# A change to a kernel

A Trainium2 kernel in Tile. Each change is traced through the code before it is run; then its result is given, and at the end why.

## The inputs

From the reference program:

~~~python
D_MODEL = 1024
BATCH = 1
SEQ = 512
DEPTH = 1
HEAD_DIM = 64
N_ATTN_HEADS = 8
ATTN_WIDTH = N_ATTN_HEADS * HEAD_DIM
DILATED_BRANCHES = ((128, 1), (512, 4), (2048, 16))
N_SSD_HEADS = 4
SSD_HEAD_DIM = 64
SSD_WIDTH = N_SSD_HEADS * SSD_HEAD_DIM
SSD_GROUPS = 2
SSD_STATE = 128
CONV_WIDTH = 4
SSD_CHUNK = 128
CONV_CH = SSD_WIDTH + 2 * SSD_GROUPS * SSD_STATE
N_MEM_HEADS = 4
MEM_WIDTH = N_MEM_HEADS * HEAD_DIM
N_MEM = 256
MIX_WIDTH = ATTN_WIDTH + SSD_WIDTH + MEM_WIDTH
N_IN_COLS = 3 * ATTN_WIDTH + SSD_WIDTH + CONV_CH + N_SSD_HEADS + MEM_WIDTH
N_BUCKETS = 32
MAX_DISTANCE = 2048
N_EXPERTS = 16
N_EXPERT_GROUPS = 4
EXPERTS_PER_GROUP = N_EXPERTS // N_EXPERT_GROUPS
TOP_K = 2
D_EXPERT = 1024
ALPHA = (2 * DEPTH) ** 0.25
BETA = (8 * DEPTH) ** -0.25
LN_EPS = 1e-5
RMS_EPS = 1e-5
kernel_name = 'hybrid_dilated_ssd_memory_moe'
~~~

The reference program's inputs, by name, type and shape:

~~~text
x: float32 [1, 512, 1024]
mem: float32 [1, 256, 1024]
w_in: float32 [1, 1024, 2820]
w_out: float32 [1, 1024, 1024]
rel_bias: float32 [32, 8]
conv_w: float32 [1, 4, 768]
conv_b: float32 [1, 768]
dt_bias: float32 [1, 4]
a_log: float32 [1, 4]
d_skip: float32 [1, 4]
ssd_norm_w: float32 [1, 256]
w_mem_kv: float32 [1, 1024, 512]
mem_bias: float32 [1, 4, 256]
ln1_g: float32 [1, 1024]
ln1_b: float32 [1, 1024]
ln2_g: float32 [1, 1024]
ln2_b: float32 [1, 1024]
w_router: float32 [1024, 16]
b_router: float32 [16]
w_gate: float32 [1, 16, 1024, 1024]
w_up: float32 [1, 16, 1024, 1024]
w_down: float32 [1, 16, 1024, 1024]
~~~

## The kernel

This version passes the check below. Parts that the changes do not touch are left out, as marked.

~~~python
import math
from contextlib import ExitStack, nullcontext
import concourse.bass as bass
import concourse.tile as tile
from concourse import mybir
from concourse.masks import make_identity
from concourse._compat import with_exitstack
F32 = mybir.dt.float32
F32R = mybir.dt.float32r
BF16 = mybir.dt.bfloat16
I32 = mybir.dt.int32
U32 = mybir.dt.uint32
AF = mybir.ActivationFunctionType
OP = mybir.AluOpType
AX = mybir.AxisListType
# ... lines 16 to 23 left out
        self.rows, self.groups, self.slots = rows, groups, rows * groups
        self.tiles = 128 // rows
# ... lines 26 to 29 left out
HEAVY, LIGHT = Kind(32, 3), Kind(64, 1)
# ... lines 31 to 37 left out
class Plan:
# ... lines 39 to 41 left out
    def add(self, eng, cost, emit, deps=(), use=(), prio=0.0, lag=0.12, wait=0.0):
        self.ops.append((eng, cost, emit, [d for d in deps if d is not None], use, prio, lag, wait))
        return len(self.ops) - 1
    def run(self):
# ... lines 46 to 52 left out
        while pending:
            best = None
            for i in pending:
                eng, cost, emit, deps, use, prio, lag, wait = self.ops[i]
# ... lines 57 to 67 left out
            eng, cost, emit, deps, use, prio, lag, _ = self.ops[i]
# ... lines 69 to 80 left out
def kernel_body(ctx, tc, x, mem, w_in, w_out, rel_bias, conv_w, conv_b, dt_bias, a_log, d_skip,
# ... lines 82 to 84 left out
    V, S, G, T = nc.vector, nc.scalar, nc.gpsimd, nc.tensor
# ... lines 86 to 89 left out
    NR, NR2, NR3, NR4, NQ = 8, 4, 3, 4, 6
    cst = ctx.enter_context(tc.tile_pool(name="cst", bufs=1))
    raws = ctx.enter_context(tc.tile_pool(name="raws", bufs=NR))
    his = ctx.enter_context(tc.tile_pool(name="his", bufs=4))
    los = ctx.enter_context(tc.tile_pool(name="los", bufs=4))
    rawm = ctx.enter_context(tc.tile_pool(name="rawm", bufs=NR2))
# ... lines 96 to 98 left out
    dram = ctx.enter_context(tc.tile_pool(name="dram", bufs=1, space=DRAM))
    banks = [pp]
    def bank(tag):
        if banks[0] is None:
            return mis("ps_g")
        return pp.tile([128, 512], F32, name=tag, tag=tag)
# ... lines 105 to 110 left out
    def bcast(ap_row, n, name, pool=cst, tag=None):
        t = pool.tile([128, n], F32, name=name, tag=tag or name)[:, :n]
        nc.gpsimd.dma_start(t, bass.AP(tensor=ap_row.tensor, offset=ap_row.offset, ap=[[0, 128], [1, n]]))
        return t
# ... lines 115 to 118 left out
    i16 = cst.tile([128, 16], F32)
    G.iota(i16, pattern=[[1, 16]], base=0, channel_multiplier=0, allow_small_or_imprecise_dtypes=True)
# ... lines 121 to 135 left out
    oneb = cst.tile([128, 128], BF16)
    G.memset(oneb, 1.0)
    NJ = -(-512 // HEAVY.slots)
    tie = cst.tile([128, 16], F32)
    G.iota(tie, pattern=[[-1, 16]], base=15, channel_multiplier=0, allow_small_or_imprecise_dtypes=True)
# ... lines 141 to 153 left out
        r = raws.tile([128, 1040], F32, name="raw")
# ... lines 155 to 182 left out
    xbuf = dram.tile([512, 1024], F32)
    es1 = ExitStack()
    esk = ExitStack()
    mixt = [rawm.tile([128, 1024], F32, name="raw").rearrange("p (a n) -> p a n", a=2) for _ in range(4)]
# ... lines 187 to 228 left out
        T.matmul(p, ah, bh, start=first, stop=False, skip_group_check=True)
        T.matmul(p, ah, bl, start=False, stop=False, skip_group_check=True)
        T.matmul(p, al, bh, start=False, stop=last, skip_group_check=True)
# ... lines 232 to 240 left out
    blks = [raws.tile([128, 1040], F32, name="raw") for _ in range(2)]
# ... lines 242 to 261 left out
    add = plan.add
    came, got = [], {}
# ... lines 264 to 266 left out
    def moved(key, tag, n, what, prio, cost=0.107):
        src, hi, lo, dst, deps = what
        def tr(i):
# ... lines 270 to 285 left out
        got[key] = [None, None]
# ... lines 287 to 290 left out
        b = add("DVE", 0.05 + n * 0.00106, lambda: V.tensor_sub(part(1, los, "lo"), v, got[key][0].bitcast(F32)), [a],
                [("hl", key)], prio, 0.2)
        return [a, b]
    def mem_kv(k, cost):
        w, kk = (k, 0) if k < 2 else (k // 2 + 1, k % 2)
        def mm(i, b):
            h, l = got["w", w]
            c = slice(b * 128, (b + 1) * 128)
            o = a2[i][:, b * 256:(b + 1) * 256]
            if i == 0:
                mm3(o, h[:, kk, c], l[:, kk, c], mh[:, k, :], ml[:, k, :], k == 0 and b == 0, k == 7)
            else:
                mm3(o, mh[:, k, c], ml[:, k, c], h[:, kk, 256:], l[:, kk, 256:], k == 0 and b == 0, k == 7)
# ... lines 304 to 375 left out
        def f(b, p):
            t = xbc[:, j, :]
            S.activation(t, p, AF.Identity, bias=cb[:, j:j + 1], scale=cw[:, 3, j:j + 1])
            for w in range(3):
                d = 3 - w
                V.scalar_tensor_tensor(t[:, d:], p[:, :512 - d], cw[:, w, j:j + 1], t[:, d:], op0=OP.mult, op1=OP.add)
# ... lines 382 to 402 left out
        nc.gpsimd.dma_start(mb, bass.AP(tensor=mem_bias.tensor, offset=mem_bias[0, h].offset, ap=[[0, 128], [1, 256]]))
# ... lines 404 to 429 left out
        r = raws.tile([128, 1040], F32, name="raw").rearrange("p (k f) -> p k f", k=4)
# ... lines 431 to 454 left out
    pw1 = es2.enter_context(tc.tile_pool(name="pw1", bufs=1, reuse_waits="tile"))
# ... lines 456 to 488 left out
    V.tensor_tensor(nx, nx, flat, op=OP.max)
    S.activation(u, nx, AF.Exp, scale=-1.0)
    V.tensor_scalar(zz, u, 2.0, None, op0=OP.add)
# ... lines 492 to 497 left out
    V.scalar_tensor_tensor(pl, pl, 1.0, zz, op0=OP.add, op1=OP.mult)
    V.tensor_scalar(dt, flat, 0.0, None, op0=OP.max)
    V.scalar_tensor_tensor(dt, pl, 2.0, dt, op0=OP.mult, op1=OP.add)
# ... lines 501 to 506 left out
    pc = bank('sc')
    T.matmul(pc[:, 0:16], tri, adf, start=True, stop=True)
    T.matmul(pc[:, 16:32], ones, adf, start=True, stop=True)
    cs = pw1.tile([128, 32], F32)
# ... lines 511 to 521 left out
    for c in range(4):
# ... lines 523 to 547 left out
        py = bank('av')
# ... lines 549 to 581 left out
        V.scalar_tensor_tensor(yy, yy, r, nrw, op0=OP.mult, op1=OP.mult)
        po = bank('tr')
# ... lines 584 to 604 left out
    at = es3.enter_context(tc.tile_pool(name="at", bufs=2, reuse_waits="tile"))
# ... lines 606 to 608 left out
    add, got = plan.add, {}
    def load(key, src, shape, prio):
        return add("SP", 0.1, lambda: got.__setitem__(("raw", key), stage(src, shape)), (), [("raw", key)], prio, 3.0)
    def parts_of(key, src, shape, prio, deps=(), pool=False, loaded=False):
# ... lines 613 to 620 left out
        return a, add(*(("Pool", 2.3) if pool else ("DVE", 1.11)), lambda: (G if pool else V).tensor_sub(part(los, "lo", F32R), got["raw", key], got["hi", key].bitcast(F32)),
                      [a], [("raw", key), ("hi", key), ("lo", key)], prio)
    def proj(key, c0, prio, deps=()):
# ... lines 624 to 626 left out
        def mm(k):
            if k == 0:
                got["pj", key] = bank("pj")
            mm3(got["pj", key], got["hi", key][:, k], got["lo", key][:, k], xh[:, k, :], xl[:, k, :], k == 0, k == 7)
# ... lines 631 to 634 left out
        if (tag, key) not in got:
# ... lines 636 to 638 left out
        key = f"q{hp}"
# ... lines 640 to 645 left out
            b = add("DVE", 0.6, lambda z=z: V.scalar_tensor_tensor(
                A()[own(1 - z), z], p()[own(z)], 0.125, A()[own(z), z].bitcast(F32), op0=OP.mult, op1=OP.subtract),
                [a], [("pj", key), ("A", hp)], prio)
            QK.setdefault((hp, z), []).extend([a, b])
    def keys(hp, prio):
        key = f"k{hp}"
# ... lines 652 to 657 left out
            b = add("DVE", 0.6, lambda z=z: V.tensor_sub(Lk()[own(z)], p()[own(z)], B()[own(z), z].bitcast(F32)), [a],
                    [("pj", key), ("B", hp), ("Lk", hp)], prio)
            c = add("Pool", 1.9, lambda z=z: G.tensor_copy(B()[own(1 - z), z], B()[own(z), z].bitcast(F32)), [a], [("B", hp)], prio)
# ... lines 661 to 663 left out
    def head(h, p1, p2):
# ... lines 665 to 692 left out
            g = add("DVE", 0.06, lambda key=key: V.tensor_scalar(got["mx", key], got["mx", key], -1.0, None, op0=OP.mult), [m],
                    [M], p1)
# ... lines 695 to 701 left out
        for i in range(4):
# ... lines 703 to 717 left out
            def high(key=key, i=i, n=n):
                got["h", key] = at.tile([128, n], F32R, name=f"pa_h{i}")
                S.activation(got["h", key], got["tr", key][:, :n], AF.Copy)
            def low(key=key, i=i, n=n):
                got["l", key] = at.tile([128, n], F32R, name=f"pa_l{i}")
                V.tensor_sub(got["l", key], got["tr", key][:, :n], got["h", key].bitcast(F32))
            def value(key=key, i=i):
                if i == 0:
                    got["av", h] = bank("av")
                weighted(pv(), slice(i * 128, 512), VV[:, i], h, got["h", key], got["l", key], i == 0, False)
            H_, L_ = (f"h{i}", h), (f"l{i}", h)
            a = add("ACT", 0.1 + n / 1280, high, [t], [("tr", key), H_], p2)
            b = add("DVE", 0.07 + n / 960, low, [a], [("tr", key), H_, L_], p2)
            w = add("PE", 2 * n / 2400, value, [b, start], [av, H_, L_], p2)
            if i == 0:
                start = w
            ends.append(w)
# ... lines 735 to 738 left out
        folded[h] = add("DVE", 0.6, lambda: V.tensor_add(mixT[hp][own(z)], pv()[own(z)], got["pv", h][own(z)]), [f],
                        [av, ("pv", h)], p2)
# ... lines 741 to 743 left out
    def mix(k, prio, deps, pool=False):
        a = add("ACT", 0.55, lambda: S.activation(mixh[:, k, :], mixT[k], AF.Copy), deps, (), prio)
        mixed[k] = add(*(("Pool", 1.2) if pool else ("DVE", 0.6)), lambda: (G if pool else V).tensor_sub(mixl[:, k, :], mixT[k], mixh[:, k, :].bitcast(F32)), [a], (), prio)
    wo, begun, third, loads = {}, {}, {}, {}
    def project(a, b, wo, ks):
        c = slice(b * 128, (b + 1) * 128)
# ... lines 750 to 771 left out
    for b in range(4):
        d = [proj_last if b < 2 else scored]
        for k in (4, 5, 6, 7, 0, 1, 2):
            key = f"wo{k // 2}"
            def fill(b=b, k=k, key=key):
                if k == 4:
                    begun[b] = bank("pj" if b < 2 else "sc")
                wo[k // 2] = got["hi", key], got["lo", key]
                project(begun[b], b, wo, [k])
            d = [add("PE", 0.64, fill, [*d, halves_of[k // 2][1], mixed[k]],
                     [("hi", key), ("lo", key), ("pj" if b < 2 else "sc", f"o{b}")], 100.0 + 10.0 * k + b)]
        third[b] = add("PE", 0.64, lambda b=b: project(begun[b], b, wo, [3]), [*d, halves_of[1][1], mixed[3]],
                       [("hi", "wo1"), ("lo", "wo1"), ("pj" if b < 2 else "sc", f"o{b}")], 90.0)
    second = {k2: parts_of(f"wp{k2}", None, (2, 512), 97.0, (), loaded=True) for k2 in (2, 3, 0)}
    with tc.manual_schedule(engines=MAN | {mybir.EngineType.PE, mybir.EngineType.Pool}):
# ... lines 787 to 789 left out
    px = ctx.enter_context(tc.tile_pool(name="px", bufs=1, side="right", reuse_waits="tile"))
    c1 = px.tile([128, 4, 1024], BF16)
    c2 = px.tile([128, 4, 1024], BF16)
    c3 = px.tile([128, 4, 1024], BF16)
    P = px.tile([128, 4, 2 * HEAVY.groups * 128], BF16)
    G.memset(P, 0.0)
    pos1 = px.tile([128, 4, 2], F32)
    base = px.tile([128, 4, 16], F32)
    lims = px.tile([128, 4, 16], F32)
# ... lines 799 to 801 left out
    meta = px.tile([128, 4, 16, 5], BF16)
    sel = px.tile([128, 4, 16], BF16)
    first = px.tile([128, 4, 16], F32)
    gs = px.tile([128, 4, 2], F32)
    for i in range(2):
        G.tensor_copy(meta[:, :, :, i], tokc[:, i])
    pxt = ctx.enter_context(tc.tile_pool(name="pxt", bufs=1, side="right", reuse_waits="tile"))
    es5 = ExitStack()
    po = es5.enter_context(tc.tile_pool(name="po", bufs=1, side="right", reuse_waits="tile"))
    pr1 = es5.enter_context(tc.tile_pool(name="pr1", bufs=1, side="right", reuse_waits="tile"))
# ... lines 812 to 833 stand in the diff
        r = res[b][:, n * 512:(n + 1) * 512]
        V.scalar_tensor_tensor(r, r, ALPHA, p, op0=OP.mult, op1=OP.add)
    def moments(b, n):
        V.bn_stats(stats[:, b, n, :], res[b][:, n * 512:(n + 1) * 512])
    def chain(eng, prio, deps, steps, use=()):
        d = list(deps)
        for cost, step in steps:
            d = [add(eng, cost, step, d, use, prio)]
        return d[0]
    def logit(b, n, prio, deps):
        key = ("lg", b, n)
        r = res[b][:, n * 512:(n + 1) * 512]
        def turn():
            got[key] = bank("tr")
# ... lines 848 to 852 left out
        def product():
            for k in range(4):
                T.matmul(lg[:, b * 16:(b + 1) * 16], got["rT", key][:, k, :], wg[:, 4 * n + k, :], start=not lgs,
                         stop=n == 1 and k == 3, skip_group_check=True)
                lgs.append(k)
        t = add("PE", 0.43, turn, deps, [("tr", key)], prio)
        c = add("ACT", 0.5, copy, [t], [("tr", key), ("rT", key)], prio)
        return t, add("PE", 0.86, product, [c], [("rT", key)], prio)
    lgs, summed, scaled = [], {}, {}
    def half(b, n, deps, prio, mprio, lprio, use):
        r = add("DVE", 0.65, lambda: residual(b, n, got["o", b, n]), deps, use, prio)
        m = add("DVE", 0.62, lambda: moments(b, n), [r], (), mprio)
        return m, logit(b, n, lprio, [r])
    def lane(b, deps, prio):
        d = deps
        def mm(k):
            if k == 4:
                got["o", b, 1] = bank("pj")
            project(got["o", b, 1], b, wo2, [k])
        for k in (4, 5, 6, 7, 0, 1, 2, 3):
            key = f"wp{k // 2}"
            d = [add("PE", 0.64, lambda k=k: mm(k), [*d, second[k // 2][1]], [("hi", key), ("lo", key), ("pj", f"l{b}")],
# ... lines 875 to 885 left out
        def shift():
            V.tensor_scalar(v()[:, 1:2].bitcast(I32), v()[:, 0:1].bitcast(I32), 1, None, op0=OP.logical_shift_right)
            V.tensor_scalar(v()[:, 3:4], v()[:, 0:1], 0.5, None, op0=OP.mult)
        steps = [(0.1, open_), (0.12, eps), (0.12, shift),
                 (0.06, lambda: V.tensor_scalar(v()[:, 2:3].bitcast(I32), v()[:, 1:2].bitcast(I32), -1.0,
# ... lines 891 to 895 left out
        steps.append((0.06, lambda: V.tensor_mul(q()[:, 3:4], q()[:, 2:3], v()[:, 2:3])))
        r = chain("DVE", 130.0 + b, [m, summed[b]], steps, [Q, W])
        t0, l0 = logits[b]
        s = chain("DVE", 130.0 + b, [r, l, l0], [
# ... lines 900 to 903 left out
    def bulk(b, q, v, deps, Q, W):
        ends, t = [], {}
        for n in range(2):
            c = slice(n * 512, (n + 1) * 512)
            r = res[b][:, c]
            pr, key, use = 300.0 + 10 * b + n, ("left", b, n), [("left", (b, n))]
            def low(c=c, r=r, key=key):
                got[key] = p2.tile([128, 512], F32, name="left")
                V.tensor_sub(got[key], r, c1[:, b, c])
            a = add("ACT", 0.7, lambda r=r: S.activation(r, r, AF.Identity, bias=q()[:, 3:4], scale=v()[:, 2:3]), deps, [Q, W], 200.0 + b)
            normed[b, n] = a
            h = add("ACT", 0.55, lambda c=c, r=r: S.activation(c1[:, b, c], r, AF.Copy), [a], (), pr)
            lw = add("DVE", 0.6, low, [h], use, pr, 0.12, 0.3)
            m = add("ACT", 0.55, lambda c=c, key=key: S.activation(c2[:, b, c], got[key], AF.Copy), [lw], use, pr)
            add("DVE", 0.6, lambda c=c, key=key: V.tensor_sub(c3[:, b, c], got[key], c2[:, b, c]), [m], use, pr, 0.12, 0.3)
# ... lines 919 to 926 stand in the diff
        s, t = sc[:, bs], {}
        s2 = s.rearrange("p a (g b) -> p a g b", b=2)
        pair = lambda x: x.rearrange("p a (g b) -> p a g b", b=2)
        ia = i16[:, None, :].to_broadcast([128, n, 16])
        def new():
            for name, z in (("sq", 4), ("t8a", 8), ("t8b", 8), ("t4a", 4), ("t4b", 4), ("ms", 16)):
                t[name] = tl(name, z)
            t["i8"] = p2.tile([128, n, 8], U32, name="i8")
            V.tensor_reduce(t["sq"][:, :, 0], s, axis=AX.X, op=OP.max)
        q = lambda i: t["sq"][:, :, i:i + 1]
        d = chain("DVE", prio, deps, [(0.1, new), (0.1, lambda: V.tensor_sub(s, s, q(0).to_broadcast([128, n, 16])))])
# ... lines 938 to 945 left out
        def group():
            for z in range(n):
                V.scalar_tensor_tensor(t["t4a"][:, z], t["t4b"][:, z], t["sq"][:, z, 1:2], k4t, op0=OP.is_equal, op1=OP.mult)
        def members():
            for z in range(n):
                V.scalar_tensor_tensor(t["ms"][:, z], k16[:, z], t["sq"][:, z, 2:3], s[:, z], op0=OP.is_equal, op1=OP.mult)
# ... lines 952 to 957 left out
        d = chain("DVE", prio, [d], [
            (0.15, first2), (0.15, then2),
            (0.07, lambda: V.tensor_tensor(t["t4b"], t["t4b"], t["t4a"], op=OP.max)),
            (0.08, lambda: V.tensor_reduce(t["sq"][:, :, 1], t["t4b"], axis=AX.X, op=OP.max)),
            (0.15, group),
            (0.08, lambda: V.tensor_reduce(t["sq"][:, :, 2], t["t4a"], axis=AX.X, op=OP.max)),
            (0.2, members),
            (0.15, best), (0.15, where),
            (0.07, lambda: V.tensor_copy(t["sq"][:, :, 0:2], t["i8"][:, :, 0:2])),
            (0.1, lambda: V.tensor_tensor(first[:, bs], ia, q(0).to_broadcast([128, n, 16]), op=OP.is_equal)),
            (0.1, lambda: V.tensor_tensor(sel[:, bs], ia, q(1).to_broadcast([128, n, 16]), op=OP.is_equal)),
            (0.1, lambda: V.tensor_tensor(sel[:, bs], sel[:, bs], first[:, bs], op=OP.add))])
        def count():
            for b in range(b0, b0 + n):
                T.matmul(pp1[:, b * 16:(b + 1) * 16], trib, sel[:, b, :], start=b == 0, stop=True, skip_group_check=True)
                if b < 3:
                    T.matmul(pp1[:, 64 + b * 16:80 + b * 16], oneb, sel[:, b, :], start=False, stop=True, skip_group_check=True)
        E = slice(0, 2)
        before = []
        if b0 == 0:
            before = [(0.1, lambda: V.tensor_mul(lims[:, bs, E], lims[:, bs, E], sel[:, bs, E]))]
        elif b0 == 3:
            before = [(0.1, lambda: V.tensor_mul(lims[:, 3, E], lims[:, 3, E], sel[:, 3, E]))]
        w = chain("DVE", prio, [d], before) if before else None
        c = add("PE", 0.12 + 0.03 * n, count, [d, *list(selected.values())[-1:]], (), mprio)
# ... lines 983 to 986 left out
        elif b0 == 2:
            steps = [(0.1, step) for step in reach2(pp1, E)] + [(0.1, lambda: V.tensor_mul(lims[:, 2, E], lims[:, 2, E], sel[:, 2, E]))]
        d = chain("DVE", prio, [c, w], steps + [(0.1, step) for step in found(pp1, bs, E, pos1)])
        def put(b):
            g = slice(*in_reach(HEAVY, b))
            pat = HEAVY.view((fwd if b < 2 else rev)[HEAVY])[:, 0, g, 0]
            for z in range(2):
                V.tensor_scalar(P32[:, b, z, g], pat, pos1[:, b, z:z + 1], None, op0=OP.is_equal)
        for b in range(b0, b0 + n):
            put_at[b] = add("DVE", 0.5, lambda b=b: put(b), [d], (), prio)
        if b0 == 2:
            chain("DVE", prio + 0.5, [d], [(0.1, lambda: reach3(pp1, E))])
# ... lines 999 to 1015 left out
    selected, put_at, normed, left_to, used = {}, {}, {}, {}, {}
    def before(kinds, z):
        return sum(k.groups * 128 for k in kinds[:z]), sum(k.slots for k in kinds[:z])
    def place(b, pos, kinds, z, reach=None, row=True):
        kind, n = kinds[z], before(kinds, z)[0]
        g = [0, kind.groups]
        if reach and kind is HEAVY:
            g = [0, reach // 32] if b < 2 else [3 - reach // 32, 3]
        pat = (fwd if b < 2 or not row else rev)[kind]
# ... lines 1025 to 1035 stand in the diff
            return pool.tile([128, 1040], F32, name="hi" if pool is his else "lo")[:, :1024]
        return (loopw if pool == "loopw" else pool).tile([128, 1040 if pool is raws else 1024], F32, name="raw")[:, :1024]
    def block(w, e, k, cols=slice(0, 1024)):
        if isinstance(e, int):
            return w[0, e][k * 128:(k + 1) * 128, cols]
        return w[0].rearrange("e d f -> (e d) f")[bass.ds(e * 1024 + k * 128, 128), cols]
    def wload(w, k, rows=None):
        r = slot(rows is not None)
        if rows is None:
            nc.sync.dma_start(r, block(*w, k))
        else:
            nc.gpsimd.indirect_dma_start(out=r, out_offset=None, in_=w,
                                         in_offset=bass.IndirectOffsetOnAxis(ap=rows[:, k:k + 1], axis=0))
# ... lines 1049 to 1053 left out
    def picked(kinds, o, b, whole=False):
        parts = [(0, kinds)] if len(set(kinds)) == 1 else [(z, kinds[z:z + 1]) for z in range(len(kinds))]
        for z, ks in parts:
# ... lines 1057 to 1060 left out
            if kind is HEAVY:
                r = slice(0, 3) if whole else slice(*in_reach(kind, b))
                yield oz.rearrange("p (e g s) -> p e g s", e=ne, g=3)[:, :, r], i[:, :, r, 0]
            else:
                r = slice(*in_reach(kind, b))
                yield oz.rearrange("p (e s) -> p e s", e=ne)[:, :, r], i[:, :, 0, 0, r]
    def gather(kinds, whole=False):
        n = before(kinds, len(kinds))[1]
        p = [bank("pj").rearrange("p (k n) -> p k n", k=2) for i in range(4)]
        for k in range(8):
            fresh = k % 2 == 0
            for b in range(4):
                for src in (c1, c2, c3):
                    for o, i in picked(kinds, p[k // 2][:, k % 2], b, whole):
                        T.matmul(o, src[:, b, k * 128:(k + 1) * 128], i, start=fresh, stop=b == 3 and src is c3,
                                 skip_group_check=True)
# ... lines 1077 to 1080 left out
    def scaled_x(src, k, n):
        if k % 2 == 0:
            S.activation(X[:, k, :n], src, AF.Identity, bias=bT[:, k:k + 1], scale=gT[:, k:k + 1])
        else:
            V.tensor_scalar(X[:, k, :n], src, gT[:, k:k + 1], bT[:, k:k + 1], op0=OP.mult, op1=OP.add)
    def targets(kinds, row):
        p = bank("pj")
        of = [z for z, kind in enumerate(kinds) for _ in range(kind.groups)]
        m = len(of)
        v = P[:, :, :m * 128].rearrange("p b (m r) -> p b m r", m=m)
        for i in range(m):
            for b in range(4):
                T.matmul(p[:, 8 * i:8 * i + 5], v[:, b, i], row(b, of[i]), start=b == 0 and i == 0, stop=b == 3,
                         skip_group_check=True)
        t = pxt.tile([128, 6, 6], F32, name="it", bufs=4)[:, :m]
        idx = pxt.tile([128, 6], I32, name="idx", bufs=4)
        gt = pxt.tile([128, 6], F32, name="gt", bufs=4)
        V.tensor_copy(t[:, :, :5], p[:, :8 * m].rearrange("p (e c) -> p e c", e=m)[:, :, :5])
        V.tensor_scalar(t[:, :, 5], t[:, :, 1], 0.0, 100000.0, op0=OP.is_equal, op1=OP.mult)
        V.tensor_add(t[:, :, 0], t[:, :, 0], t[:, :, 1])
        for kind in dict.fromkeys(kinds):
            c = [i for i in range(m) if kinds[of[i]] is kind]
            c = slice(c[0], c[-1] + 1)
            V.tensor_scalar(t[:, c, 0], t[:, c, 0], float(kind.tiles), chunk_of[kind], op0=OP.mult, op1=OP.add)
        V.tensor_tensor(idx[:, :m], t[:, :, 5], t[:, :, 0], op=OP.add)
        V.tensor_reduce(gt[:, :m], t[:, :, 2:5], axis=AX.X, op=OP.add)
# ... lines 1107 to 1110 left out
    add("X", 0.0, lambda: wo2.__setitem__(1, (got["hi", "wp1"], got["lo", "wp1"])), [second[1][1]])
# ... lines 1112 to 1119 left out
    def gather_early():
        banks_, tags = {}, ("pj", "pj", "sc", "sc")
        nonlocal X
        def mm(b, i):
            first = i not in banks_
            if first:
                banks_[i] = bank(tags[i]).rearrange("p (k n) -> p k n", k=2)
            g = slice(*in_reach(HEAVY, b))
            for k in (2 * i, 2 * i + 1):
                o = banks_[i][:, k % 2, :2 * HEAVY.slots].rearrange("p (e g s) -> p e g s", e=2, g=3)[:, :, g]
                T.matmul(o, res[b][:, k * 128:(k + 1) * 128], P32[:, b, :, g], start=first and k == 2 * i, stop=b == 3,
                         skip_group_check=True)
        def scaled_(i, k):
            nonlocal X, room
            if room is None:
                room = late.tile([128, 4096], F32, name="X", tag="a")
                X = room[:, :8 * 2 * HEAVY.slots].rearrange("p (k n) -> p k n", k=8)
            scaled_x(banks_[i][:, k % 2, :2 * HEAVY.slots], k, 2 * HEAVY.slots)
# ... lines 1138 to 1144 stand in the diff
    X = room = None
    gather_early()
    for b in range(4):
        ends = left_to[b] + used[b]
        for eng, cost, step in residue(b):
# ... lines 1150 to 1155 stand in the diff
        lambda: V.reciprocal(gr_, gr_),
        lambda: V.tensor_mul(gs, top[:, :, 0:2], gr_[:, :, None].to_broadcast([128, 4, 2])))])
    with tc.manual_schedule(engines=MAN | {mybir.EngineType.PE, mybir.EngineType.Pool}):
        plan.run()
    quarters_ = late.tile([128, 4, 1024], F32, name="quarters", tag="b")
    quarters = [quarters_[:, i] for i in range(4)] + [room[:, 2048:3072], room[:, 3072:]]
    es5.close()
# ... lines 1163 to 1168 left out
    def mis(name):
        return pm.tile([128, 512], F32, name=name, tag="mis")
    loopw = ctx.enter_context(tc.tile_pool(name="loopw", bufs=NR3, reuse_waits="tile"))
    pe = ctx.enter_context(tc.tile_pool(name="pe", bufs=2, reuse_waits="tile"))
    pf = ctx.enter_context(tc.tile_pool(name="pf", bufs=1, reuse_waits="tile"))
    def gemm(kind, w, rows, L, a, wait=None):
        for k in range(8):
            r = wload(w, k, rows)
            for g in range(kind.groups):
                for t in range(kind.tiles):
                    T.matmul(out_of(kind, a, t, g), L(k, g), r[:, t * kind.chunk:(t + 1) * kind.chunk],
                             start=k == 0 and g * kind.chunk % 512 == 0, stop=k == 7, tile_position=(0, t * kind.rows),
                             skip_group_check=True)
# ... lines 1182 to 1184 left out
    def sums(kind, n=2):
        width = kind.groups * kind.chunk
        return [(slice(c, min(c + 512, width)), acc()) for c in range(0, width, 512)]
    def of_x(kind, x):
        return lambda k, g: X[:, k, x + g * kind.rows:x + (g + 1) * kind.rows]
# ... lines 1190 to 1205 left out
    def turn(kind, hh, H=None):
# ... lines 1207 to 1209 left out
        for q in range(0, n, 4):
            m = min(4, n - q)
            p = mis("ps_h")
# ... lines 1213 to 1222 left out
    def to_rows(kind, y, idx):
        for g in range(kind.groups):
            nc.gpsimd.indirect_dma_start(
                out=xbuf.rearrange("t (n c) -> (t n) c", n=kind.tiles), out_offset=bass.IndirectOffsetOnAxis(ap=idx[:, g:g + 1], axis=0),
                in_=y[:, g * kind.chunk:(g + 1) * kind.chunk], in_offset=None, bounds_check=512 * kind.tiles - 1,
                oob_is_err=False, compute_op=OP.add)
    def down(kind, wd, rows, H, idx, gt):
# ... lines 1230 to 1233 left out
        for g in range(kind.groups):
            c = slice(g * kind.chunk, (g + 1) * kind.chunk)
# ... lines 1236 to 1238 left out
            else:
                S.activation(y[:, c], src, AF.Copy, scale=gt[:, g:g + 1])
        to_rows(kind, y, idx)
    def rest():
        n_more = nc.values_load(nlefti[0:1, 0:1], min_val=0, max_val=16 * NJ)
        with tc.If(n_more > 0):
            with tc.For_i(0, n_more, 1):
                room, used = pxt.tile([128, 512], F32, name="xt"), [0]
# ... lines 1247 to 1253 left out
                def count(pattern, base, step):
                    t = part(*[n for _, n in pattern])
                    G.iota(t, pattern=pattern, base=base, channel_multiplier=step, allow_small_or_imprecise_dtypes=True)
                    return t
                wt = count([[-16, NJ], [-1, 16]], 16 * NJ, 0)
                eid = count([[0, NJ], [1, 16]], 0, 0)
# ... lines 1260 to 1263 left out
                V.tensor_mul(big, rem, wt)
                V.tensor_reduce(pick[:, 0:1], big.rearrange(rf), axis=AX.X, op=OP.max)
                V.tensor_scalar(big, wt, pick[:, 0:1], None, op0=OP.is_equal)
                V.tensor_sub(rem, rem, big)
# ... lines 1268 to 1272 left out
                V.tensor_scalar(oh, eid[:, 0, :], pick[:, 1:2], None, op0=OP.is_equal)
# ... lines 1274 to 1277 left out
                ohb = oh[:, None, :].to_broadcast([128, 4, 16])
                V.tensor_mul(t4, pos2, ohb)
                V.tensor_reduce(posx, t4, axis=AX.X, op=OP.add)
                V.tensor_scalar(posx, posx, pick[:, 2:3], None, op0=OP.subtract)
                for i in range(5):
                    V.tensor_mul(t4, meta[:, :, :, i], ohb)
                    V.tensor_reduce(r4[:, :, i], t4, axis=AX.X, op=OP.add)
                V.tensor_copy(row1, r4)
                rowf = pe.tile([128, 8], F32, name="rowf", bufs=1)
                num = part(16)
                V.scalar_tensor_tensor(num, oh, 1.0, numf, op0=OP.mult, op1=OP.mult, accum_out=pick[:, 4:5])
# ... lines 1289 to 1291 left out
                rows = pe.tile([128, 8], I32, name="rows", bufs=1)
                V.tensor_copy(rows, rowf)
                for b in range(4):
                    place(b, posx[:, b:b + 1], (HEAVY,), 0, row=False)
                gather((HEAVY,), whole=True)
                idx, gt = targets((HEAVY,), lambda b, e: row1[:, b, :])
                wrows = [w[0].rearrange("e d f -> (e d) f") for w in (w_gate, w_up, w_down)]
                hh = gate(HEAVY, wrows[0], rows, 0)
                gated(hh, up(HEAVY, wrows[1], rows, 0))
                down(HEAVY, wrows[2], rows, turn(HEAVY, hh, X[:, :, HEAVY.slots:]), idx, gt)
# ... lines 1302 to 1320 stand in the diff
        red(rk[:, 0], t)
        V.tensor_tensor(t, sel, rb, op=OP.mult)
        red(rk[:, 1], t)
        V.tensor_sub(rk[:, 1], rk[:, 1], rk[:, 0])
        to = lambda i, x: x[:, :, None].to_broadcast([128, 4, 16])
        V.tensor_tensor(gp, ib, to(0, rk[:, 0]), op=OP.is_equal)
        V.tensor_tensor(t, ib, to(1, rk[:, 1]), op=OP.is_equal)
        selp = pf.tile([128, 4, 16], BF16, name="selp")
        V.tensor_tensor(selp, gp, t, op=OP.add)
        V.tensor_tensor(gp, gp, gs[:, :, 0:1].to_broadcast([128, 4, 16]), op=OP.mult)
        V.tensor_tensor(t, t, gs[:, :, 1:2].to_broadcast([128, 4, 16]), op=OP.mult)
# ... lines 1332 to 1336 left out
        pw = mis("ps_c")
        for b in range(4):
            T.matmul(pw[:, b * 16:(b + 1) * 16], trib, selp[:, b, :], start=b == 0, stop=True, skip_group_check=True)
            if b < 3:
                T.matmul(pw[:, 64 + b * 16:80 + b * 16], oneb, selp[:, b, :], start=False, stop=True, skip_group_check=True)
        E = slice(0, 16)
# ... lines 1343 to 1348 left out
        V.tensor_tensor(lims, lims, selp, op=OP.mult)
        for step in found(pw, slice(0, 4), E, posx):
            step()
        over = pf.tile([128, 4, 16], BF16, name="over")
        V.tensor_tensor(over, selp, lims, op=OP.subtract)
        pcnt = mis("ps_c")
        for b in range(5):
            for i in range(min(b + 1, 4)):
                T.matmul(pcnt[:, b * 16:(b + 1) * 16], trib if i == b else oneb, over[:, i, :], start=b == 0, stop=i in (b, 3),
                         skip_group_check=True)
        pos2 = wide("pos2", 4, 16)
        V.scalar_tensor_tensor(pos2, pcnt[:, :64].rearrange("p (b e) -> p b e", b=4), 1.0, over, op0=OP.add, op1=OP.mult)
        rem = wide("rem", NJ, 16)
        V.tensor_tensor(rem, pcnt[:, None, 64:80].to_broadcast([128, NJ, 16]), lim, op=OP.is_gt)
        nleft = wide("nleft", 1)
# ... lines 1364 to 1370 stand in the diff
    def kind_of(j):
        return HEAVY if j < N_HEAVY else LIGHT
    def pair_of(i):
        return tuple(kind_of(j) for j in PROG[i // 2 * 2:i // 2 * 2 + 2])
    for i, j in enumerate(PROG):
        z, kinds = i % 2, pair_of(i)
        kind, x = kinds[z], before(kinds, z)[1]
# ... lines 1378 to 1384 stand in the diff
            H = prev[0]()
        au = up(kind, (w_up, e), None, x)
        if i == 15:
            break
        gated(hh, au)
        if prev is not None:
            prev[1](H)
        c = before(kinds, z)[0] // 128
        to = kind, e, idx[:, c:c + kind.groups], gt[:, c:c + kind.groups]
        prev = lambda hh=hh, kind=kind: turn(kind, hh), lambda H, to=to: down(to[0], (w_down, to[1]), None, H, *to[2:])
        if z == 0 and i < 14:
            for b in range(4):
                for y in range(2):
                    j2 = PROG[i + 2 + y]
                    place(b, posx[:, b, j2:j2 + 1], pair_of(i + 2), y)
        elif i < 14:
# ... lines 1401 to 1407 stand in the diff
            T.matmul(p[e_ * 64:(e_ + 1) * 64, b * 128:(b + 1) * 128], P[:, b, e_ * 192:e_ * 192 + 64], identb, start=b == 0, stop=True,
                     tile_position=(0, e_ * 64), skip_group_check=True)
    S.activation(PT, p, AF.Copy)
    gate2 = pf.tile([128, 1], F32)
    for e_ in range(2):
        V.tensor_copy(gate2[e_ * 64:(e_ + 1) * 64], gt[e_ * 64:(e_ + 1) * 64, e_:e_ + 1])
    wd = [[slot() for _ in range(2)] for _ in range(8)]
    CH = [slice(0, 512), slice(512, 1024)]
    q = pf.tile([128, 8, 4], F32)
    g2b, b2b, H15_, y_, *rr = [slot() for _ in range(8)]
    for c in CH:
        for k in range(8):
            for r, w in zip(wd[k], (e14, e15)):
# ... lines 1421 to 1426 stand in the diff
    su = pf.tile([128, 2, 4], F32)
    sq = pf.tile([128, 2, 4], F32)
    junk = y_[:, :512]
    zz = {}
    plan = Plan(dict(acc=2, mis=4))
    add, got = plan.add, {}
    plan.free.update(SP=0.0, PE=0.0, ACT=0.0, DVE=0.0)
    def comes(dst, src, bytes_, deps=()):
        return add("SP", bytes_ / 400e3, lambda: nc.sync.dma_start(dst, src), deps, (), 0.1 * len(plan.ops), 1.2)
    rr_in = {}
    for n in range(2):
        for b in range(4):
            rr_in[n, b] = comes(rr[b][:, CH[n]], xbuf[b * 128:(b + 1) * 128, CH[n]], 262144)
    def turned_():
        p = got["ps_h"] = mis("ps_h")
        for k in range(4):
            T.transpose(p[:, k * 128:(k + 1) * 128], hh[:, k * 128:(k + 1) * 128], ident)
    g15 = add("DVE", 0.66, lambda: V.tensor_mul(hh[:, c15], hh[:, c15], a15), (), (), 1.0)
    t15 = add("PE", 0.43, turned_, [g15], [("mis", "h")], 3.0, 0.2)
    h15 = add("ACT", 0.6, lambda: S.activation(H15, got["ps_h"].rearrange("p (k s) -> p k s", k=8), AF.Copy), [t15], [("mis", "h")], 3.0, 0.2)
    def step(k, n):
        if k == 0:
            got["p", n] = acc()
        for e_, H_ in ((0, H14), (1, H15)):
            T.matmul(got["p", n][e_ * 64:(e_ + 1) * 64], of_h(LIGHT, H_)(k, 0), wd[k][e_][:, CH[n]], start=k == 0, stop=k == 7,
                     tile_position=(0, e_ * 64), skip_group_check=True)
    def part(n, which):
        c = CH[n]
        if which == 0:
            S.activation(yh[:, c], got["p", n], AF.Copy, scale=gate2)
        else:
            V.scalar_tensor_tensor(yl[:, c], got["p", n], gate2, yh[:, c].bitcast(F32), op0=OP.mult, op1=OP.subtract)
    def spread(n, b):
        p = got["ps_y", n, b] = mis("ps_y")
        for y in (yh, yl):
            T.matmul(p, PT[:, b * 128:(b + 1) * 128], y[:, CH[n]], start=y is yh, stop=y is yl)
    def sums_(n, b):
        r = rr[b][:, CH[n]]
        V.scalar_tensor_tensor(r, got["ps_y", n, b], 1.0, r, op0=OP.mult, op1=OP.add, accum_out=su[:, n, b:b + 1])
    def square(b, n):
        S.activation(junk, rr[b][:, CH[n]], AF.Square, bias=q[:, 0, b:b + 1], accum_out=sq[:, n, b:b + 1])
    def mean(b):
        V.tensor_scalar(q[:, 1, b:b + 1], su[:, 0, b:b + 1], su[:, 1, b:b + 1], -1.0 / 1024.0, op0=OP.add, op1=OP.mult)
    def root(c, step):
# ... lines 1471 to 1475 left out
        elif step == 2:
            V.tensor_scalar(var, sq[:, 0, c], -0.5 / 1024.0, -0.5 * LN_EPS, op0=OP.mult, op1=OP.add)
        elif step == 3:
            V.tensor_add(var, var, d)
        elif step == 4:
            V.scalar_tensor_tensor(var, sq[:, 1, c], -0.5 / 1024.0, var, op0=OP.mult, op1=OP.add)
        elif step == 5:
            S.activation(s, var, AF.Sqrt, scale=-2.0)
# ... lines 1484 to 1491 left out
    def centre(b, n):
        if b not in zz:
            zz[b] = raws.tile([128, 1040], F32, name="z", tag="raw")[:, :1024]
        V.scalar_tensor_tensor(zz[b][:, CH[n]], rr[b][:, CH[n]], q[:, 1, b:b + 1], g2b[:, CH[n]], op0=OP.add, op1=OP.mult)
    def norm(b, n):
        r = rr[b][:, CH[n]]
# ... lines 1498 to 1500 left out
    for n in range(2):
        d = [h15]
        for k in range(8):
            d = [add("PE", 0.86, lambda k=k, n=n: step(k, n), d, [("acc", f"p{n}")], 6.0 + 4 * n, 0.2)]
# ... lines 1505 to 1508 left out
        for b in range(4):
            s_ = add("PE", 0.46, lambda n=n, b=b: spread(n, b), [l], [("mis", f"y{n}{b}")], 11.0 + 0.1 * n + 0.01 * b, 0.2)
            done[n, b] = add("DVE", 0.74, lambda n=n, b=b: sums_(n, b), [s_, rr_in[n, b]], [("mis", f"y{n}{b}")], 12.0 + n + 0.01 * b, 0.07)
            if n == 0:
                about[b] = add("DVE", 0.07, lambda b=b: V.tensor_scalar(q[:, 0, b:b + 1], su[:, 0, b:b + 1], -1.0 / 512.0, None, op0=OP.mult),
                               [done[n, b]], (), 11.0, 0.2)
# ... lines 1515 to 1517 left out
    for c in (slice(0, 1), slice(1, 2), slice(2, 4)):
# ... lines 1519 to 1534 left out
def kernel(**inputs):
# ... lines 1536 to 1542 left out
    for name in _INS:
        a = _np.ascontiguousarray(inputs[name])
        arrays[f"in_{name}_dram"] = a
        args.append(nc.dram_tensor(f"in_{name}_dram", a.shape, _mybir.dt.from_np(a.dtype), kind="ExternalInput").ap())
    for i, (shape, dtype) in enumerate(_OUTS):
        dt = _mybir.dt.from_np(_np.dtype(dtype))
        args.append(nc.dram_tensor(f"out_{i}_dram", shape, dt, kind="ExternalOutput").ap())
# ... lines 1550 to 1552 left out
    got = tuple(r.results[0][f"out_{i}_dram"] for i in range(len(_OUTS)))
    return got[0]
~~~

## The check

Each version is built for the chip and then run in the instruction-level simulator with its race detector on. The run must end, and the outputs must be finite and agree with the reference within bounds. A version can fail by a data race, a semaphore race, a deadlock, NaN or inf, wrong values, a read of memory that it has not written, or a refusal by the build. The simulator fills memory that was never written with NaN and refuses most reads of bytes that still belong to an earlier tile. Tile gives a tile its slot at its first write; tiles of one tag take their slots in the order in which the code first writes them, while other ready work may be reordered; a deadlock over slots is found when the kernel is built.

## Change 1, to the kernel above

~~~diff
--- before.py
+++ after.py
@@ -812,22 +812,18 @@
     p2 = es5.enter_context(tc.tile_pool(name="p2", bufs=2, side="right", reuse_waits="tile"))
     pr0 = es5.enter_context(tc.tile_pool(name="pr0", bufs=1, side="right", reuse_waits="tile"))
     g1b = bcast(ln1_g[0], 1024, "g1b", po)
+    b1b = bcast(ln1_b[0], 1024, "b1b", po)
     raw2 = ctx.enter_context(tc.tile_pool(name="raw2", bufs=NR4, reuse_waits="tile"))
-    b1b = raw2.tile([128, 1024], F32, name="raw")
-    nc.sync.dma_start(b1b, bass.AP(tensor=ln1_b[0].tensor, offset=ln1_b[0].offset, ap=[[0, 128], [1, 1024]]))
     res = [(po, po, pr1, pr0)[3 - b].tile([128, 1024], F32, name=f"res{b}") for b in (3, 2, 1, 0)][::-1]
     res_in = {}
     for b in range(4):
         res_in[b] = add("SP", 0.1, lambda b=b: nc.sync.dma_start(res[b], x[b * 128:(b + 1) * 128, :]), (), (), 0.0, 3.0 + 1.5 * b)
     scale = [add("DVE", 0.6, lambda t=t: V.tensor_scalar(t, t, ALPHA, None, op0=OP.mult), [res_in[3]], (), 145.0, 3.0) for t in (b1b, g1b)]
-    def biased():
-        for b in range(4):
-            nc.sync.dma_start(xbuf[b * 128:(b + 1) * 128, :], b1b)
-    add("SP", 0.1, biased, scale[:1])
     lg = bank('av')
     pp1 = bank('av')
     stats = po.tile([128, 4, 2, 6], F32)
     top = po.tile([128, 4, 8], F32)
+    sc32 = po.tile([128, 256], F32, name="sc32")
     P32 = po.tile([128, 4, 2, HEAVY.groups, HEAVY.rows], F32)
     sc = po.tile([128, 4, 16], F32)
     def residual(b, n, p):
@@ -919,8 +915,10 @@
             ends.append(lw)
         left_to[b] = ends + scale
     def residue(b):
-        return [*[("DVE", 0.66, lambda c=c: V.tensor_mul(res[b][:, c], res[b][:, c], g1b[:, c])) for c in (slice(0, 512), slice(512, 1024))],
-                ("Pool", 1.0, lambda: nc.gpsimd.dma_start(xbuf[b * 128:(b + 1) * 128, :], res[b], accum_op=OP.add))]
+        cs = (slice(0, 512), slice(512, 1024))
+        return [*[("DVE", 0.61, lambda f=f, g=g, c=c: f(res[b][:, c], res[b][:, c], g[:, c]))
+                  for f, g in ((V.tensor_mul, g1b), (V.tensor_add, b1b)) for c in cs],
+                ("ACT", 0.1, lambda: nc.scalar.dma_start(xbuf[b * 128:(b + 1) * 128, :], res[b]))]
     def select(b0, n, prio, deps, mprio):
         bs = slice(b0, b0 + n)
         tl = lambda name, *shape: p2.tile([128, n, *shape], F32, name=name)
@@ -1025,11 +1023,14 @@
         return V.tensor_scalar(P[:, b, n + g[0] * 128:n + g[1] * 128], pat[:, g[0] * 128:g[1] * 128], pos, None,
                                op0=OP.is_equal)
     cnt = [0]
-    cycle = NR * [raws] + NR2 * [rawm] + NR4 * [raw2] + NQ * ["quarter"] + 4 * [his] + 4 * [los] + NR3 * ["loopw"]
-    turns = 24 * cycle
+    turns = NR * [raws] + 24 * (NR2 * [rawm] + NR4 * [raw2] + NQ * ["quarter"] + 4 * [his] + 4 * [los] + NR * [raws] + NR3 * ["loopw"])
+    loop_slots = []
     def slot(loop=False):
-        pool = "loopw" if loop else turns[cnt[0]]
-        n, cnt[0] = turns[:cnt[0]].count(pool), cnt[0] + (not loop)
+        if loop:
+            loop_slots.append(loop_slots.pop(0))
+            return loop_slots[-1]
+        pool = turns[cnt[0]]
+        n, cnt[0] = turns[:cnt[0]].count(pool), cnt[0] + 1
         if pool == "quarter":
             return quarters[n % NQ]
         if pool is his or pool is los:
@@ -1138,7 +1139,7 @@
         for i in range(4):
             d, use = [], [(tags[i], f"g{i}")]
             for b in range(4):
-                d = [add("PE", 0.45, lambda b=b, i=i: mm(b, i), [*d, put_at[b], normed[b, i // 2]], use, 140.0 + i)]
+                d = [add("PE", 0.45, lambda b=b, i=i: mm(b, i), [*d, put_at[b], normed[b, i // 2]], use, 270.0 + i)]
                 used.setdefault(b, []).extend(d)
             for k in (2 * i, 2 * i + 1):
                 add("DVE" if k % 2 else "ACT", 0.45, lambda i=i, k=k: scaled_(i, k), d + dl, use, 280.0 + i)
@@ -1150,6 +1151,24 @@
             ends = [add(eng, cost, step, ends, (), 405.0 + 10 * b, 0.12, 0.3)]
     for b in range(4):
         add("DVE", 0.5, lambda b=b: [place(b, pos1[:, b, z:z + 1], (HEAVY, HEAVY), z, REACH[b]) for z in range(2)], [put_at[b]], (), 402.0)
+    key, rank, numf = [px.tile([128, 16], F32, name=name) for name in ("key", "rank", "numf")]
+    num = px.tile([128, 16], I32)
+    sq16 = sc32.rearrange("p (a b) -> p a b", a=16)
+    def totals():
+        got["tot"] = bank("tr")
+        for b in range(4):
+            T.matmul(got["tot"][:, 0:16], oneb, sel[:, b, :], start=b == 0, stop=b == 3, skip_group_check=True)
+    q16 = lambda x, i: x[:, :, None].to_broadcast([128, 16, 16]) if i else x[:, None, :].to_broadcast([128, 16, 16])
+    tot = add("PE", 0.2, totals, list(put_at.values()), [("tr", "tot")], 320.0)
+    tot = add("DVE", 0.17, lambda: V.scalar_tensor_tensor(key, got["tot"][:, 0:16], 16.0, tie, op0=OP.mult, op1=OP.add), [tot],
+              [("tr", "tot")], 299.0)
+    chain("DVE", 299.0, [tot], [
+        (0.4, lambda: V.tensor_tensor(sq16, q16(key, 0), q16(key, 1), op=OP.is_gt)),
+        (0.4, lambda: V.tensor_reduce(rank, sq16, axis=AX.X, op=OP.add)),
+        (0.4, lambda: V.tensor_tensor(sq16, q16(rank, 0), q16(i16, 1), op=OP.is_equal)),
+        (0.4, lambda: V.tensor_tensor(sq16, sq16, q16(i16, 0), op=OP.mult)),
+        (0.4, lambda: V.tensor_reduce(numf, sq16, axis=AX.X, op=OP.add)),
+        (0.2, lambda: V.tensor_copy(num, numf))])
     gr_ = po.tile([128, 4], F32)
     chain("DVE", 400.0, list(put_at.values()), [(0.13, step) for step in (
         lambda: V.tensor_add(gr_, top[:, :, 0], top[:, :, 1]),
@@ -1302,19 +1321,6 @@
     def sort():
         wide = lambda name, *shape: pf.tile([128, *shape], F32, name=name)
         red = lambda o, i: V.tensor_reduce(o, i, axis=AX.X, op=OP.add)
-        pc = mis("ps_c")
-        for b in range(4):
-            T.matmul(pc[:, 0:16], oneb, sel[:, b, :], start=b == 0, stop=b == 3, skip_group_check=True)
-        key, rank, numf = wide("key", 16), wide("rank", 16), wide("numf", 16)
-        sq = pxt.tile([128, 512], F32, name="xt")[:, :256].rearrange("p (a b) -> p a b", a=16)
-        V.scalar_tensor_tensor(key, pc[:, 0:16], 16.0, tie, op0=OP.mult, op1=OP.add)
-        V.tensor_tensor(sq, key[:, None, :].to_broadcast([128, 16, 16]), key[:, :, None].to_broadcast([128, 16, 16]), op=OP.is_gt)
-        red(rank, sq)
-        V.tensor_tensor(sq, rank[:, None, :].to_broadcast([128, 16, 16]), i16[:, :, None].to_broadcast([128, 16, 16]), op=OP.is_equal)
-        V.tensor_tensor(sq, sq, i16[:, None, :].to_broadcast([128, 16, 16]), op=OP.mult)
-        red(numf, sq)
-        num = pf.tile([128, 16], I32, name="num")
-        V.tensor_copy(num, numf)
         rb, ib = rank[:, None, :].to_broadcast([128, 4, 16]), i16[:, None, :].to_broadcast([128, 4, 16])
         t, rk, gp = wide("t416", 4, 16), wide("rk", 2, 4), wide("gp", 4, 16)
         V.tensor_tensor(t, first, rb, op=OP.mult)
@@ -1364,7 +1370,7 @@
         V.tensor_reduce(nleft, rem.rearrange("p j e -> p (j e)"), axis=AX.X, op=OP.add)
         nlefti = pf.tile([128, 1], I32, name="nlefti")
         V.tensor_copy(nlefti, nleft)
-        return num, numf, pos2, rem, nlefti
+        return pos2, rem, nlefti
     posx = pf.tile([128, 4, 16], F32)
     def number(j, engines):
         return j if j < FIX else nc.values_load(num[0:1, j:j + 1], engines=engines, min_val=0, max_val=15)
@@ -1378,7 +1384,7 @@
         e = number(j, [mybir.EngineType.SP])
         hh = gate(kind, (w_gate, e), None, x)
         if i == 0:
-            num, numf, pos2, rem, nlefti = sort()
+            pos2, rem, nlefti = sort()
         if z == 0:
             idx, gt = targets(kinds, lambda b, e: meta[:, b, PROG[i + e], :])
         if prev is not None:
@@ -1401,7 +1407,7 @@
             gather(pair_of(i + 1))
     e14, e15 = to[1], e
     H14, (c15, a15) = H, au[0]
-    PT = px.tile([128, 512], F32R)
+    PT = slot()[:, :512].bitcast(F32R)
     p = mis("ps_pt")
     for b in range(4):
         for e_ in range(2):
@@ -1421,6 +1427,7 @@
                 nc.sync.dma_start(r[:, c], block(w_down, w, k, c))
     for t, src in ((g2b, ln2_g[0]), (b2b, ln2_b[0])):
         nc.sync.dma_start(t, bass.AP(tensor=src.tensor, offset=src.offset, ap=[[0, 128], [1, 1024]]))
+    loop_slots += rr
     rest()
     H15 = H15_[:, :512].rearrange("p (k s) -> p k s", k=8)
     yh, yl = [pe.tile([128, 1024], F32R, name=name, bufs=1) for name in ("yh", "yl")]
~~~

### Trace

1. The diff, in its order.
   - `b1b` moves from a `raw2` slot loaded on SP to a `po` tile through `bcast`. `biased` and its write of `xbuf` go. `sc32` [128,256] is added to `po`.
   - `residue`: two multiplies, two adds of `b1b`, then a plain ACT DMA to `xbuf`, in place of the Pool accumulating DMA.
   - `turns` swaps the order of raws and loopw; `slot(True)` rotates `loop_slots`.
   - The priority of `mm(b, i)` goes from 140 to 270.
   - `key, rank, numf, num` move to `px` and are computed in the plan, with a PSUM bank under tag `tr`.
   - `sort` loses that block and returns three values.
   - `PT` comes from `slot()`, bitcast to F32R.
   - `loop_slots += rr` precedes `rest()`.

2. `xbuf` contents. Before, rows started as ALPHA*b1 and gained res*g1b. Now `res = res*g1b`, then `res = res + b1b`, then a plain store. Does `b1b` carry ALPHA by then? `scale` still runs over `(b1b, g1b)`, and `left_to[b] = ends + scale` is a dependency of every residue step, so both are scaled. The default arguments `f=f, g=g, c=c` bind each pair. The comprehension puts f,g outside and cs inside: mul half 0, mul half 1, add half 0, add half 1. The values agree.

3. Does anything read `res[b]` before it is overwritten? `ends = left_to[b] + used[b]` holds the `lw` subtractions, which read r after the c1 copy, and the `gather_early` matmuls. The priority change alters only list order; `used[b]` still names those operations. Each `add` in the printed loop chains on the one before, so a multiply follows the reads.

4. `xbuf` writers. The ACT DMA writes 128 rows per b. Later `to_rows` on gpsimd accumulates into the same DRAM tile. The Trainium skill warns that an accumulate beside another write of the same bytes loses data unless the earlier completion is awaited. `xbuf` is a tile of the `dram` pool, so the write-after-write dependency is tracked and gets a semaphore. No cast or accumulate remains, so an ACT-issued DMA is legal. The removed write and its wait go together, and every row of the 512 is still written: b*128 for b=0..3.

5. `res[b]` is read by that DMA while `es5.close()` follows. Its tiles are released after all accessors, the DMA included, so the later occupants wait.

6. Ranking. Old: `sq[a,b] = key[b] > key[a]`. New: `q16(key, 0)` is `x[:, None, :]`, varying over b, and `q16(key, 1)` varies over a, compared `is_gt`: the same. Next is `rank[b] == i16[a]`: `q16(rank,0)` and `q16(i16,1)`, the same. Multiplying by `q16(i16,0)`, index b, and reducing over b gives the expert of rank a. The key is count*16 + `tie`, exact in fp32 and distinct.

7. Does the count see all of `sel`? `totals` depends on all `put_at` values, and each `put` follows the DVE chain that wrote `sel[:, b]`. The matmuls use start at b=0 and stop at b=3 in one bank region of 16 columns. The bank is named in `use` as `("tr","tot")` by both the PE and the DVE operation, so it frees after the read. One tensor input comes from PSUM and `tie` from SBUF: legal for VectorE. Cyclic wait? The DVE operation depends only on `tot`, and earlier `tr` users are turn and copy, which need nothing from it.

8. Late binding: the DVE lambdas read `key`, `rank`, `numf` when `plan.run()` is called. Could `key` be rebound? Between them the printed lines bind only `gr_`, so each still names its tile. `sq16` is written before each read. `sc32` sits in `po`, live through the plan. `num` in `px` outlives the loop; `number` and `rest` read the outer `num` and `numf` respectively, and inside `rest` a local `num` is written before use, as its line shows. `sort` still reads `rank` from the outer scope.

9. Slot arithmetic. Cycle: 8 raws, then 4 rawm, 4 raw2, 6 quarter, 4 his, 4 los, 8 raws, 3 loopw = 33. Loads before the tail: gate and up for i=0..15 give 256. Down runs at i=1..14, giving 112. The sum is 368, if left-out lines take no slots. First trip: indices 0..7 raws. Middle: index 38 is loopw. Index 368: (368-8) mod 33 = 30, loopw, which is `PT`. `wd` takes 369,370 (loopw), 371..374 rawm, 375..378 raw2, 379..384 the six quarters. `g2b,b2b,H15_,y_` take four his. `rr` is the remaining four of eight, 389..392: all los.

10. Deadlock over slots? loopw holds `PT` and two `wd`, exactly three, and the loop no longer takes loopw. `zz` takes four tiles of raws; none of the tail tiles lies there, and the weights before it are finished. his and los hold four each. First-write order within his: g2b, b2b, H15_, y_ (first written by a square); in los: rr0..rr3.

11. Quarters: `n % NQ` for 379..384 walks all six once, so no two `wd` tiles alias. The `room` columns from 2048 up are quarters 4 and 5, as defined. The tail reads `H14`, `H15`, and those `room` columns only as the last two `wd` tiles.

12. `PT`: 512 fp32 columns of a 1024-wide slot, written by `S.activation(PT, p, AF.Copy)` with F32R output, then read by `spread` as F32R. All 128 rows are written (two halves of 64, four b). Nothing else takes that slot.

13. The loop. `slot(True)` pops rr0 first and rotates over four tiles. 24 loads per trip give six full turns: load 0 is rr0, load 12 is rr0, load 23 is rr3. Each reload writes a tile that earlier matmuls read; tile dependencies order them, and the back edge is a full barrier. After `rest()` the `rr_in` DMAs overwrite whole halves.

14. Those tiles may be first written inside `tc.If`. When the branch is not taken, does `rr_in` still wait for the earlier los weights, indices 356..359? Those were consumed by matmuls before `rest()`. The reuse wait may be attached inside the branch; how its state joins after it is not printed. No printed line shows an omission, and when taken the branch cannot expose stale data, since `rr_in` writes before `sums_` reads.

15. Space: `po` gains 4096 + 1024 bytes, `px` loses 2048 and gains 256. The total cannot be formed from the printed lines.

16. Forecast: values, bank use and slot counts close. The riskiest new access is the indirect load into `rr` in the conditional loop, closed by tile dependencies on `rr` and by the full later overwrite. Residual doubt lies in the branch join and in space. A pass is expected.

Verdict before the run: it passes the check (chance of passing: 77 in 100).

### Result

The version passed the check. It also gave the right result on a Trainium2 chip.

## Why change 1 passed

A near version deadlocked:

~~~text
DeadlockException: Deadlock detected!
Tile raw_9098 (needed by I-8913, BassTileConditionalBlock from kernel.py::1259) is waiting for a slot of tag 'raw' (without tag= or offset=, a tile's tag is its name) of pool 'loopw' (bufs=3); all of that tag's slots are held by raw_8832, raw_8846, raw_8847.
If the tiles on a line above must be live at the same time, raise bufs= for their tag or give some of them another tag.
  line 1552, in kernel: with _tile.TileContext(nc) as tc:
~~~

From that version to this one:

~~~diff
--- before.py
+++ after.py
@@ -1025,7 +1025,11 @@
     cnt = [0]
     turns = NR * [raws] + 24 * (NR2 * [rawm] + NR4 * [raw2] + NQ * ["quarter"] + 4 * [his] + 4 * [los] + NR * [raws] + NR3 * ["loopw"])
+    loop_slots = []
     def slot(loop=False):
-        pool = "loopw" if loop else turns[cnt[0]]
-        n, cnt[0] = turns[:cnt[0]].count(pool), cnt[0] + (not loop)
+        if loop:
+            loop_slots.append(loop_slots.pop(0))
+            return loop_slots[-1]
+        pool = turns[cnt[0]]
+        n, cnt[0] = turns[:cnt[0]].count(pool), cnt[0] + 1
         if pool == "quarter":
             return quarters[n % NQ]
@@ -1424,4 +1428,5 @@
     for t, src in ((g2b, ln2_g[0]), (b2b, ln2_b[0])):
         nc.sync.dma_start(t, bass.AP(tensor=src.tensor, offset=src.offset, ap=[[0, 128], [1, 1024]]))
+    loop_slots += rr
     rest()
     H15 = H15_[:, :512].rearrange("p (k s) -> p k s", k=8)
~~~

The riskiest place is the set of slots that must stay live across `rest()`. Printed loads before the tail take 16·8 + 16·8 + 14·8 = 368 turns. Index 368 falls at (368−8) mod 33 = 30, so `PT` and the first two `wd` tiles hold all three `loopw` slots. `spread` and `step` read them only after `rest()`, so they cannot be released before it.

The near version's `slot(True)` asked `loopw` for a new tile inside the conditional block. Its message names that wait: pool `loopw` with `bufs=3`, all held by `raw_8832`, `raw_8846`, `raw_8847`. These are likely `PT` and the two `wd` tiles, since the message gives only numbers. The builder's rule, from the message, is that a tile whose tag has every slot held cannot get one until a holder is released, and here the holders are read only after the block.

The passing version takes no new `loopw` tile there. `loop_slots += rr` supplies four existing tiles (turns 389 to 392, all `los`), and `loop_slots.append(loop_slots.pop(0))` rotates them: 24 loads, six rounds. Their loop contents are dead afterwards, because `comes(rr[b][:, CH[n]], ...)` rewrites both halves of each before `sums_` reads them. Elsewhere, `xbuf` gets the scaled `b1b` through `V.tensor_add` before the plain store.

The trace in hindsight. Steps 9, 10 and 13 decided it: the turn count, "loopw holds `PT` and two `wd`, exactly three", and the rotation over `rr`. That matches the near version's message. Recounted, 368, 30, 389 to 392, six rounds and the byte changes of step 15 all hold. 

Step 9 rested on left-out lines taking no turns, and the message's three held tiles fit that count. The pass settles space (step 15) and, for the path that the simulated run took, the branch join left open in step 14. The chip run gave a right result, but whether it entered the conditional loop is not shown.

To carry over. When later tiles are moved into a rotating pool, count the turns to see which tiles hold its slots across a conditional block, and check whether code inside the block asks that same pool for a new tile or reuses tiles whose contents are rewritten afterwards.
